# A change to a kernel

A Trainium2 kernel in raw Bass. Each change is traced through the code before it is run; then its result is given, and at the end why.

## The inputs

From the reference program:

~~~python
D_MODEL = 1024
BATCH = 1
SEQ = 256
DEPTH = 2
HEAD_DIM = 128
QBLOCK = 128
A_HEADS = 4
A_KV_RANK = 256
IDX_HEADS = 4
IDX_DIM = 64
DSA_TOPK = 256
B_HEADS = 4
CMP_LEN = 32
CMP_STRIDE = 16
SEL_BLOCK = 64
N_SEL = 8
WINDOW = 512
C_HEADS = 8
NUM_BUCKETS = 32
MAX_DISTANCE = 128
D_FF = 2816
N_EXPERTS = 8
TOP_K = 2
EXPERT_FF = 3584
RMS_EPS = 1e-6
NEG_BIG = -1e30
N_EVEN = (DEPTH + 1) // 2
N_ODD = DEPTH // 2
EVEN_SPLITS = (A_HEADS * HEAD_DIM, A_KV_RANK, IDX_HEADS * IDX_DIM, IDX_DIM, IDX_HEADS,
               B_HEADS * HEAD_DIM, 6 * HEAD_DIM, 3 * B_HEADS)
EVEN_IN = sum(EVEN_SPLITS)
MIX_EVEN = (A_HEADS + B_HEADS) * HEAD_DIM
MIX_ODD = C_HEADS * HEAD_DIM
kernel_name = 'hybrid_dsa_nsa_stickbreak_moe'
_drawn_inputs = setup_inputs
def setup_inputs(seed: int = 0) -> dict:
    key = jax.random.key(seed)
    ks = jax.random.split(key, 32)
    f32 = jnp.float32
    def nrm(k, shape, scale):
        return jax.random.normal(k, shape, f32) * scale
    def gain(k, shape):
        return 1.0 + 0.02 * jax.random.normal(k, shape, f32)
    hd = HEAD_DIM
    return {
        'x': nrm(ks[0], (BATCH, SEQ, D_MODEL), 1.0),
        'rel_bias': nrm(ks[1], (NUM_BUCKETS, A_HEADS + B_HEADS), 0.2),
        'ev_norm_mix': gain(ks[2], (N_EVEN, D_MODEL)),
        'ev_w_in': nrm(ks[3], (N_EVEN, D_MODEL, EVEN_IN), D_MODEL ** -0.5),
        'ev_kv_norm': gain(ks[4], (N_EVEN, A_KV_RANK)),
        'ev_w_uk': nrm(ks[5], (N_EVEN, A_KV_RANK, hd), A_KV_RANK ** -0.5),
        'ev_w_uv': nrm(ks[6], (N_EVEN, A_KV_RANK, hd), A_KV_RANK ** -0.5),
        'ev_cmp_pos': nrm(ks[7], (N_EVEN, 2, CMP_LEN, hd), 0.02),
        'ev_cmp_w1': nrm(ks[8], (N_EVEN, 2, CMP_LEN * hd, hd), (CMP_LEN * hd) ** -0.5),
        'ev_cmp_w2': nrm(ks[9], (N_EVEN, 2, hd, hd), hd ** -0.5),
        'ev_w_out': nrm(ks[10], (N_EVEN, MIX_EVEN, D_MODEL), MIX_EVEN ** -0.5),
        'ev_norm_ffn': gain(ks[11], (N_EVEN, D_MODEL)),
        'ev_w_gate': nrm(ks[12], (N_EVEN, D_MODEL, D_FF), D_MODEL ** -0.5),
        'ev_w_up': nrm(ks[13], (N_EVEN, D_MODEL, D_FF), D_MODEL ** -0.5),
        'ev_w_down': nrm(ks[14], (N_EVEN, D_FF, D_MODEL), D_FF ** -0.5),
        'od_norm_mix': gain(ks[15], (N_ODD, D_MODEL)),
        'od_w_qkv': nrm(ks[16], (N_ODD, D_MODEL, 3 * MIX_ODD), D_MODEL ** -0.5),
        'od_w_out': nrm(ks[17], (N_ODD, MIX_ODD, D_MODEL), MIX_ODD ** -0.5),
        'od_norm_ffn': gain(ks[18], (N_ODD, D_MODEL)),
        'od_w_router': nrm(ks[19], (N_ODD, D_MODEL, N_EXPERTS), D_MODEL ** -0.5),
        'od_w_gate': nrm(ks[20], (N_ODD, N_EXPERTS, D_MODEL, EXPERT_FF), D_MODEL ** -0.5),
        'od_w_up': nrm(ks[21], (N_ODD, N_EXPERTS, D_MODEL, EXPERT_FF), D_MODEL ** -0.5),
        'od_w_down': nrm(ks[22], (N_ODD, N_EXPERTS, EXPERT_FF, D_MODEL), EXPERT_FF ** -0.5),
        'final_norm': gain(ks[23], (D_MODEL,)),
    }
def setup_inputs(seed=0):
    import zlib
    import numpy as np
    out = dict(_drawn_inputs(seed))
    spreads = {}
    factors = {'ev_kv_norm': 8.0,
     'ev_cmp_pos': 4.459,
     'od_norm_ffn': 2.718,
     'final_norm': 8.401,
     'od_norm_mix': 3.641}
    for name, (base, spread) in spreads.items():
        noise = np.random.default_rng([zlib.crc32(name.encode()), seed]).standard_normal(out[name].shape)
        drawn = base * np.exp(spread * noise) if base else spread * noise
        out[name] = __import__('jax').numpy.asarray(drawn.astype(out[name].dtype))
    for name, factor in factors.items():
        out[name] = (out[name] * factor).astype(out[name].dtype)
    return out
~~~

## The kernel

This version passes the check below. Parts that the changes do not touch are left out, as marked.

~~~python
from contextlib import ExitStack
import numpy as np
import concourse.bass as bass
from concourse import mybir
F32 = mybir.dt.float32
F32R = mybir.dt.float32r
ALU = mybir.AluOpType
ACT = mybir.ActivationFunctionType
AX = mybir.AxisListType
P = 128
SEQ = 256
D = 1024
KD = D // P
T = SEQ // P
HD = 128
AH = BH = 4
CH = 8
RANK = 256
IDX_DIM = 64
NB = 32
MAX_DIST = 128
CMP_LEN, CMP_STRIDE = 32, 16
NCMP = (SEQ - CMP_LEN) // CMP_STRIDE + 1
NCP = NCMP + 1
# ... lines 25 to 27 left out
NE = 8
# ... lines 29 to 33 left out
W = 512
# ... lines 35 to 42 left out
UNIT = 2048
R = 6
H = 3
FFN_CHUNKS = [(f, min(W, FF - f)) for f in range(0, FF, W)]
MOE_CHUNKS = [(f, min(W, EFF - f)) for f in range(0, EFF, W)]
def bucket_rows():
    dist = np.arange(SEQ)
    half = NB // 2
# ... lines 51 to 77 left out
def build(nc, x_d, rel_bias, ev_norm_mix, ev_w_in, ev_kv_norm, ev_w_uk, ev_w_uv, ev_cmp_pos, ev_cmp_w1,
          ev_cmp_w2, ev_w_out, ev_norm_ffn, ev_w_gate, ev_w_up, ev_w_down, od_norm_mix, od_w_qkv, od_w_out,
          od_norm_ffn, od_w_router, od_w_gate, od_w_up, od_w_down, final_norm, out_d):
    win = ev_w_in[0].rearrange("(p k) n -> p k n", k=KD)
# ... lines 82 to 89 left out
    U_CMP = len(units)
# ... lines 91 to 93 left out
    U_WO = [0, 0]
    U_WO[0] = len(units)
# ... lines 96 to 114 left out
    U_WO[1] = len(units)
# ... lines 116 to 137 left out
    with ExitStack() as ctx:
        def sb(name, shape, dt=F32):
            return ctx.enter_context(nc.sbuf_tensor(name, shape, dt))
        def sem(name):
            return ctx.enter_context(nc.semaphore(name))
        raw = sb("raw", [P, R, UNIT])
        hi = sb("hi", [P, H, UNIT], F32R)
# ... lines 145 to 151 stand in the diff
        arena_at = nc.sbuf_base
        sb("arena", [P, 2 * KD * SEQ])
        qT = nc.alloc_sbuf_tensor_at("qT", [P, 8, SEQ], F32, offset=arena_at)
        bias_kT = nc.alloc_sbuf_tensor_at("bias_kT", [P, 8, SEQ], F32, offset=arena_at + 4 * KD * SEQ)
        xs_hi = nc.alloc_sbuf_tensor_at("xs_hi", [P, T, D], F32R, offset=arena_at)
        xs_lo = nc.alloc_sbuf_tensor_at("xs_lo", [P, T, D], F32R, offset=arena_at + 4 * KD * SEQ)
# ... lines 158 to 171 stand in the diff
        pos_sb = sb("pos_sb", [CMP_LEN, 2, HD])
        posT = sb("posT", [P, 2, CMP_LEN])
        kv_gain = sb("kv_gain", [P, RANK])
        wr = sb("wr", [P, KD, NE])
        wr_hi = sb("wr_hi", [P, KD, NE], F32R)
        wr_lo = sb("wr_lo", [P, KD, NE], F32R)
# ... lines 178 to 186 stand in the diff
        expsum = sb("expsum", [P, 2, 4])
        inv = sb("inv", [P, 2, 4])
        top8 = sb("top8", [P, 8])
# ... lines 190 to 202 left out
        before = sb("before", [P, P])
        place = sb("place", [P, T, P], F32R)
# ... lines 205 to 208 left out
        ps = ctx.enter_context(nc.psum_tensor("ps", [P, 8, W], F32))
        iqT = kv[:, 0:2 * SEQ].rearrange("p (b s) -> p b s", b=2)
        ikT = kv[:, 2 * SEQ:3 * SEQ]
        akT = kv[:, 3 * SEQ:4 * SEQ]
        skT = kv[:, 4 * SEQ:5 * SEQ]
        wkT = kv[:, 5 * SEQ:6 * SEQ]
# ... lines 215 to 225 stand in the diff
        lo_ready = sem("lo_ready")
        units_used = sem("units_used")
        x_loaded = sem("x_loaded")
        gain_loaded = [sem(f"gain_loaded{i}") for i in range(5)]
        buckets_loaded = sem("buckets_loaded")
        small_loaded = sem("small_loaded")
# ... lines 232 to 243 left out
        bias_flipped = sem("bias_flipped")
        bias_copied = sem("bias_copied")
        bias_masked = sem("bias_masked")
        proj_copied = sem("proj_copied")
# ... lines 248 to 254 left out
        akv_copied = sem("akv_copied")
        idx_done = sem("idx_done")
        idx_relu = sem("idx_relu")
# ... lines 258 to 269 stand in the diff
        logits_ready = sem("logits_ready")
        exps_done = sem("exps_done")
        probs_ready = sem("probs_ready")
# ... lines 273 to 317 left out
        g_hT_ready = sem("g_hT_ready")
        dve_chain = sem("dve_chain")
        act_chain = sem("act_chain")
# ... lines 321 to 329 stand in the diff
        def key_bias(b):
            kind, t = BATCH[b]
            heads = slice(0, AH) if kind == "dsa" else slice(AH, AH + BH)
            if kind == "cmp":
                first = P * (1 - t) + CMP_LEN - 1
                return bias_kT[:, heads, first:first + CMP_STRIDE * (keys(b) - 1) + 1:CMP_STRIDE]
# ... lines 336 to 347 left out
        def unit3(ring, n):
            a, b = shape_of(n)
            return unit(ring, n).rearrange("p (a b) -> p a b", a=a)
# ... lines 351 to 356 left out
        def _(sp):
            for n, (pieces, a, b) in enumerate(units):
                if n >= R:
                    sp.wait_ge(lo_ready, n - R + 1)
                for src, d, cnt in pieces:
                    sp.dma_start(unit3(raw, n)[:, :, d:d + cnt], src).then_inc(raw_landed[n % R], 16)
            with sp.Fori(0, NE) as e:
                for i, (kind, c, q) in enumerate(moe_order):
                    n = U_MOE + i
                    sp.wait_ge(lo_ready, at(n - R + 1, e, PER))
                    if kind == "down":
                        src = moe_down[bass.ds(e, 1), c, :, 2 * q:2 * q + 2, :].rearrange("e p j n -> (e p) j n")
                    else:
                        view = moe_gate if kind == "gate" else moe_up
                        src = view[bass.ds(e, 1), :, 4 * q:4 * q + 4, W * c:W * c + W].rearrange(
                            "e p k f -> (e p) k f")
                    sp.dma_start(unit3(raw, n), src).then_inc(raw_landed[n % R], 16)
            sp.wait_ge(out_ready, T)
            sp.dma_start(out_d[0].rearrange("(t p) d -> p t d", p=P), work[:, 0:T, :]).then_inc(out_stored, 16)
# ... lines 376 to 380 left out
        def _(pool):
            pool.memset(ident[:], 0.0).then_inc(ident_ready, 1)
# ... lines 383 to 396 left out
            pool.dma_start(diag_d, diag_sb[:]).then_inc(diag_stored, 16)
            pool.wait_ge(diag_stored, 16)
            pool.dma_start(hankel, bass.AP(tensor=diag_d.tensor, offset=diag_d.offset,
                                           ap=[[1, P], [SEQ + P, CH], [1, SEQ]])).then_inc(hankel_loaded, 16)
# ... lines 401 to 432 left out
        def _(act):
            chain = [0]
            def link(ins):
                chain[0] += 1
                ins.then_inc(act_chain, 1)
                act.wait_ge(act_chain, chain[0])
# ... lines 439 to 441 left out
            act.dma_start(bucket_sb[:], buckets_d).then_inc(buckets_loaded, 16)
            act.dma_start(pos_sb[:], ev_cmp_pos[0].rearrange("j l d -> l j d")).then_inc(small_loaded, 16)
            act.dma_start(wuk[:], ev_w_uk[0].rearrange("(p k) d -> p k d", k=2)).then_inc(small_loaded, 16)
            act.dma_start(wuv[:], ev_w_uv[0].rearrange("(p k) d -> p k d", k=2)).then_inc(small_loaded, 16)
            act.dma_start(w2[:], ev_cmp_w2[0].rearrange("j p d -> p j d")).then_inc(small_loaded, 16)
            act.dma_start(kv_gain[:], row_to_all(ev_kv_norm[0])).then_inc(small_loaded, 16)
            act.dma_start(wr[:], od_w_router[0].rearrange("(p k) e -> p k e", k=KD)).then_inc(small_loaded, 16)
            act.dma_start(gain[:, 1, :], row_to_all(gains[1])).then_inc(gain_loaded[1], 16)
            done = [0]
            def split(n, e=None):
                act.wait_ge(raw_landed[n % R], at(landed(n), e, 16 * PER // R))
                if n >= H:
                    act.wait_ge(units_used, at(n - H + 1, e, PER))
                act.activation(unit(hi, n), unit(raw, n), ACT.Copy).then_inc(hi_ready, 1)
            def splits_to(n):
                while done[0] < n:
                    split(done[0])
                    done[0] += 1
# ... lines 460 to 473 left out
            act.activation(diag_sb[:], ps[0:CH, 7, 0:SEQ + P], ACT.Copy).then_inc(diag_copied, 1)
            splits_to(H)
            xT_high(0)
            def projected(g, n):
                splits_to(n + 2)
                act.wait_ge(units_used, n)
            projected(0, 2)
            act.activation(iqT, score_psum(0, SEQ)[:, 0:2, :], ACT.Copy).then_inc(proj_copied, 1)
            act.activation(ikT, ps[:, 1, 0:SEQ], ACT.Copy).then_inc(proj_copied, 1)
            projected(1, 4)
            act.activation(qT[:, 0:4, :], score_psum(2, SEQ), ACT.Copy).then_inc(proj_copied, 1)
            for a in range(4):
                act.wait_ge(bias_flipped, a + 1)
                act.activation(bias_kT[:, 2 * a:2 * a + 2, :], ps[:, 4 + a, :].rearrange("p (h s) -> p h s", h=2),
                               ACT.Copy).then_inc(bias_copied, 1)
            projected(2, 6)
            act.activation(tok[:], ps[:, 4:6, :], ACT.Copy).then_inc(proj_copied, 1)
            for i, t in enumerate((1, 0)):
# ... lines 492 to 495 left out
                act.activation(logit_tile(0, n), score_psum(6, n), ACT.Relu, scale=IDX_DIM ** -0.5)\
                    .then_inc(idx_relu, 1)
# ... lines 498 to 501 left out
            act.activation(qT[:, 4:8, :], score_psum(2, SEQ), ACT.Copy).then_inc(proj_copied, 1)
# ... lines 503 to 506 left out
            act.activation(rawT, score_psum(0, SEQ)[:, 0:2, :], ACT.Copy).then_inc(proj_copied, 1)
            act.activation(kv[:, 4 * SEQ:6 * SEQ].rearrange("p (b s) -> p b s", b=2),
                           score_psum(0, SEQ)[:, 2:4, :], ACT.Copy).then_inc(proj_copied, 1)
            act.wait_ge(akv_done, 1)
            act.activation(akT, ps[:, 5, 0:SEQ], ACT.Copy).then_inc(akv_copied, 1)
# ... lines 512 to 526 stand in the diff
                for h in range(4):
                    ins = act.activation(prob_tile(b, n)[:, h, :], logit_tile(b, n)[:, h, :], ACT.Exp,
                                         bias=negmax[:, b % 2, h:h + 1], accum_out=expsum[:, b % 2, h:h + 1])
                ins.then_inc(exps_done, 1)
            def copy_probT(b, n, bank):
                act.wait_ge(probT_done, b + 1)
                if n < P:
                    act.activation(probT[0:n, 0], ps[0:n, bank, :].rearrange("p (h q) -> p h q", h=4),
                                   ACT.Copy).then_inc(probT_copied, 1)
                else:
                    act.activation(probT[:, 0:n // P], ps[:, bank:bank + n // P, :].rearrange("p t (h q) -> p t h q", h=4),
                                   ACT.Copy).then_inc(probT_copied, 1)
            def heads_hi(g, heads, t, bank):
# ... lines 540 to 554 stand in the diff
                total = len(ffn_order(chunks))
                per_c = T * len(chunks)
                def to(n):
                    n = min(n, total)
                    if e is None:
                        splits_to(first + n)
# ... lines 561 to 570 left out
                for c, (g_end, u_end, d_end) in enumerate(ends):
                    w = chunks[c][1]
                    to(g_end + 2)
                    act.wait_ge(units_used, at(first + g_end, e, PER))
# ... lines 575 to 593 left out
            for g in range(6):
                splits_to(U_QKV + 2 * g + 4)
                act.wait_ge(units_used, U_QKV + 2 * g + 2)
                if g < 2:
                    act.activation(qT[:, 4 * g:4 * g + 4, :], score_psum(2 * g, SEQ), ACT.Copy, scale=SCALE)\
                        .then_inc(proj_copied, 1)
                elif g < 4:
                    act.activation(bias_kT[:, 4 * g - 8:4 * g - 4, :], score_psum(2 * g, SEQ), ACT.Copy)\
                        .then_inc(proj_copied, 1)
                else:
                    act.activation(v1[:, :, W * (g - 4):W * (g - 4) + W], ps[:, 2 * g - 8:2 * g - 6, :], ACT.Copy)\
                        .then_inc(proj_copied, 1)
            splits_to(U_WO[1] + H)
            def sigmoids(b):
# ... lines 608 to 612 left out
                act.activation(logit_tile(b, n), zt, ACT.Sigmoid, scale=-1.0).then_inc(rest_ready, 1)
# ... lines 614 to 616 left out
            for b in range(NSTICK):
# ... lines 618 to 621 left out
                act.wait_ge(pv_done, NBATCH + b + 1)
# ... lines 623 to 625 left out
            act.activation(wr_hi[:], wr[:], ACT.Copy).then_inc(wr_hi_ready, 1)
            xT_high(3)
            act.activation(xs_hi[:], work[:, 0:T, :], ACT.Copy).then_inc(xs_hi_ready, 1)
            for t in range(T):
                act.wait_ge(router_max, t + 1)
                act.activation(rexp[:, t], rlog[:, t, 0:NE], ACT.Exp, bias=rneg[:, t:t + 1]).then_inc(router_exp, 1)
            def gathered_high(e=None):
                for b in range(2):
                    act.wait_ge(gathered, at(b + 1 if e is None else b + 3, e, 2))
                    act.activation(xg_hi[:, 4 * b:4 * b + 4, :], ps[:, 2 + b, :].rearrange("p (k s) -> p k s", k=4),
                                   ACT.Copy).then_inc(xg_hi_ready, 1)
            def y_high(e=None):
                act.wait_ge(units_used, at(U_MOE if e is not None else U_MOE + NE * PER, e, PER))
                act.activation(y_hi, ps[:, 0:2, :].rearrange("p a n -> p (a n)"), ACT.Copy).then_inc(y_hi_ready, 1)
            fits = few(act)
            with act.If(fits):
                gathered_high()
                with act.Fori(0, NE) as e:
# ... lines 644 to 650 left out
                    for c, (g_end, u_end, d_end) in enumerate(GB):
                        to(g_end + 2)
                        act.wait_ge(units_used, at(U_MOE + g_end, e, PER))
                        if c:
                            act.wait_ge(g_h_done, at(c, e, NC))
                        act.activation(work[:, 0, 0:W], ps[:, 4 + 2 * c % 3, :], ACT.Silu).then_inc(g_silu_done, 1)
                        to(u_end + 2)
                        if c == 2:
                            act.wait_ge(placeT_done, at(1, e, 1))
                            act.activation(placeT[:], ps[:, 2, 0:SEQ], ACT.Copy).then_inc(placeT_ready, 1)
# ... lines 661 to 672 left out
        def _(dve):
            chain = [0]
            def link(ins):
                chain[0] += 1
                ins.then_inc(dve_chain, 1)
                dve.wait_ge(dve_chain, chain[0])
# ... lines 679 to 683 left out
            def splits_to(n):
                while done[0] < n:
                    split(done[0])
                    done[0] += 1
# ... lines 688 to 696 left out
            def norm(i, vcount):
                rms(i, lambda t: x[:, t, :], D, 0, vcount)
                dve.wait_ge(gain_loaded[i], 16)
                for t in range(T):
                    dve.scalar_tensor_tensor(out=work[:, t, :], in0=x[:, t, :], scalar=stat[:, 2 + t:3 + t],
                                             in1=gain[:, i % 2, :], op0=ALU.mult, op1=ALU.mult)\
                        .then_inc(xs_ready if i < 4 else out_ready, 1)
            def xT_low(i):
                for b in range(4):
                    dve.wait_ge(xT_hi_ready, 4 * i + b + 1)
                    dst = xT_lo[:, 2 * b:2 * b + 2, :]
# ... lines 708 to 713 stand in the diff
            splits_to(2)
            xT_low(0)
            splits_to(4)
# ... lines 717 to 722 stand in the diff
            for t in range(T):
                link(dve.tensor_tensor_reduce(work[:, 1, RANK * t:RANK * t + RANK], tok[:, t, 0:RANK],
                                              tok[:, t, 0:RANK], 1.0, 0.0, ALU.mult, ALU.add, stat[:, 4 + t:5 + t]))
            dve.tensor_scalar(stat[:, 4:6], stat[:, 4:6], 1.0 / RANK, EPS, ALU.mult, ALU.add).then_inc(var_ready, 1)
            def index_sum(i, t):
                n = P * (t + 1)
                dve.wait_ge(idx_relu, i + 1)
# ... lines 730 to 738 left out
            def top_keys(i, t):
                n = P * (t + 1)
                dve.wait_ge(idx_masked, i + 1)
                src = iscore[:, t, 0:n]
                for r in range(TOPK // 8):
                    link(dve.max(top8[:], src))
                    link(dve.match_replace(topw[:, 0:n], top8[:], src, TAKEN))
                    src = topw[:, 0:n]
                link(dve.tensor_tensor(iscore[:, t, 0:n], topw[:, 0:n], iscore[:, t, 0:n], ALU.is_equal))
# ... lines 748 to 750 left out
            link(dve.reciprocal(stat[:, 6:8], stat[:, 6:8]))
            dve.wait_ge(small_loaded, 16 * 6)
            for t in range(T):
# ... lines 754 to 791 stand in the diff
                dve.wait_ge(scores_done, b + 1)
                lt = logit_tile(b, n)
                link(dve.scalar_tensor_tensor(out=lt, in0=score_psum(2 * (b % 2), n), scalar=SCALE, in1=key_bias(b),
                                              op0=ALU.mult, op1=ALU.add))
                if kind == "dsa":
# ... lines 797 to 811 left out
            def heads_lo(i, heads, t, bank):
                dve.wait_ge(oT_hi_ready, i + 1)
                dve.tensor_tensor(xT_lo[:, heads, P * t:P * t + P], ps[:, bank, :].rearrange("p (h q) -> p h q", h=4),
                                  xT_hi[:, heads, P * t:P * t + P].bitcast(F32), ALU.subtract).then_inc(oT_ready, 1)
            dve.wait_ge(bias_masked, 1)
# ... lines 817 to 831 stand in the diff
                    dve.wait_ge(units_used, U_WO[layer] + 2 * n + 2)
                    for t in range(T):
                        xs = x[:, t, W * n:W * n + W]
                        link(dve.tensor_tensor(xs, xs, ps[:, 2 * n + t, :], ALU.add))
            add_out(0)
            splits_to(U_FFN + H - 1)
            norm(1, 3)
            xT_low(1)
            def ffn(chunks, first, e=None, cbase=0):
# ... lines 841 to 858 left out
                for c, (g_end, u_end, d_end) in enumerate(ends):
# ... lines 860 to 864 left out
                    dve.wait_ge(units_used, at(first + u_end, e, PER))
                    for t in range(T):
# ... lines 867 to 870 left out
                        dve.tensor_tensor(work[:, 1, W * t:W * t + w], work[:, 0, W * t:W * t + w],
                                          ps[:, 4 + (4 * c + 2 + t) % 3, 0:w], ALU.mult).then_inc(h_done, 1)
# ... lines 873 to 876 left out
                dve.wait_ge(units_used, at(first + total, e, PER))
# ... lines 878 to 895 left out
            def sticks(b):
                t, g = STICK[b]
                n = P * (t + 1)
                if b >= 2:
                    dve.wait_ge(probT_done, NBATCH + b - 1)
# ... lines 901 to 908 left out
                dve.tensor_tensor(pt, beta, pt, ALU.mult).then_inc(sticks_done, 1)
# ... lines 910 to 962 left out
            def add_scattered(i, e=None):
                first = 0 if e is not None else 4 * NE
# ... lines 965 to 976 left out
            with dve.If(fits):
                make_place()
                gathered_low()
                with dve.Fori(0, NE) as e:
# ... lines 981 to 987 left out
                    for c, (g_end, u_end, d_end) in enumerate(GB):
# ... lines 989 to 1007 left out
                        dve.tensor_tensor(hT_lo[:, :, 0:P], ps[:, 7, :].rearrange("p (j q) -> p j q", q=P),
                                          hT_hi[:, :, 0:P].bitcast(F32), ALU.subtract).then_inc(g_hT_ready, 1)
# ... lines 1010 to 1021 left out
        def _(pe):
            used = [0]
            def take(n, e=None):
                pe.wait_ge(lo_ready, at(n + 1, e, PER))
            def three(out, s_hi, s_lo, m_hi, m_lo, start, stop):
                pe.matmul(out, s_hi, m_hi, start=start, stop=False, skip_group_check=True)
                pe.matmul(out, s_hi, m_lo, start=False, stop=False, skip_group_check=True)
                return pe.matmul(out, s_lo, m_hi, start=False, stop=stop, skip_group_check=True)
            def project_T(first, blocks, bank, extra=None):
                for q in range(2):
                    n = first + q
                    take(n)
                    wh, wl = unit3(hi, n), unit3(lo, n)
# ... lines 1035 to 1048 left out
                    ins.then_inc(units_used, 1)
            def project(first, banks):
                for q in range(2):
                    n = first + q
                    take(n)
                    wh, wl = unit3(hi, n), unit3(lo, n)
# ... lines 1055 to 1059 left out
                    ins.then_inc(units_used, 1)
            def transpose_x(i):
                pe.wait_ge(xs_ready, 2 * i + 2)
                for b in range(4):
                    for k in range(2):
                        for t in range(T):
                            o = k * SEQ + t * P
                            ins = pe.transpose(ps[:, b, o:o + P], work[:, t, 2 * b + k::KD], ident[:])
                    ins.then_inc(xT_done, 1)
                pe.wait_ge(xT_ready, 4 * i + 4)
            pe.wait_ge(buckets_loaded, 32)
            pe.matmul(ps[0:CH, 7, 0:SEQ + P], rel_sb[:], bucket_sb[:], start=True, stop=True).then_inc(diag_done, 1)
# ... lines 1072 to 1081 stand in the diff
                                    start=True, stop=True)
                ins.then_inc(bias_flipped, 1)
            pe.wait_ge(bias_copied, 4)
            project(4, (4, 5))
            pe.wait_ge(proj_copied, 2)
            for i, t in enumerate((1, 0)):
                n = P * (t + 1)
                if i:
                    pe.wait_ge(idx_relu, i)
# ... lines 1091 to 1096 left out
            pe.wait_ge(proj_copied, 3)
# ... lines 1098 to 1106 left out
            pe.wait_ge(small_loaded, 16 * 6)
            for k in range(2):
                pe.matmul(ps[:, 5, 0:SEQ], wuk[:, k, :], latT[:, k, :], start=(k == 0), stop=(k == 1))
            for t in range(T):
                for k in range(2):
# ... lines 1112 to 1141 stand in the diff
                if b >= 2:
                    pe.wait_ge(logits_ready, b - 1)
                kT = {"dsa": akT, "sel": skT, "win": wkT, "cmp": ckT}[kind]
                out = score_psum(2 * (b % 2), n)
                for h in range(4):
                    hq = h if kind == "dsa" else AH + h
                    ins = pe.matmul(out[:, h, :], qT[:, hq, P * t:P * t + P], kT[:, 0:n], start=True, stop=True)
                ins.then_inc(scores_done, 1)
            def transpose_probs(b, b_tile, n, bank):
                for c in range(max(n // P, 1)):
                    m = min(n, P)
                    for h in range(4):
                        ins = pe.transpose(ps[0:m, bank + c, P * h:P * h + P], prob_tile(b_tile, n)[:, h, P * c:P * c + m],
                                           ident[:])
# ... lines 1156 to 1161 stand in the diff
                pe.wait_ge(probs_ready, b + 1)
# ... lines 1163 to 1169 stand in the diff
                for c in range(max(n // P, 1)):
                    m = min(n, P)
# ... lines 1172 to 1180 stand in the diff
                    project(U_WO[layer] + 2 * n, (2 * n, 2 * n + 1))
            project_out(0)
            transpose_x(1)
            def ffn(chunks, first, e=None, cbase=0):
# ... lines 1185 to 1187 left out
                def bank_free(c, i):
# ... lines 1189 to 1191 left out
                    pc, pi = gi // 4, gi % 4
                    pe.wait_ge(silu_done if pi < 2 else h_done, at(T * (cbase + pc) + pi % 2 + 1, e, per_c))
                def gate_or_up(c, base, i0, start_n):
                    w = chunks[c][1]
                    nk = UNIT // w
                    for q in range(cu[c][0]):
                        n = first + start_n + q
                        take(n, e)
                        wh, wl = unit3(hi, n), unit3(lo, n)
# ... lines 1201 to 1209 left out
                        ins.then_inc(units_used, 1)
# ... lines 1211 to 1220 left out
                def down(c, start_n):
                    w = chunks[c][1]
                    pe.wait_ge(hT_ready, at(T * (cbase + c) + T, e, per_c))
                    for q in range(cu[c][1]):
                        n = first + start_n + q
                        take(n, e)
                        wh, wl = unit3(hi, n), unit3(lo, n)
# ... lines 1228 to 1236 left out
                        ins.then_inc(units_used, 1)
# ... lines 1238 to 1253 left out
            pe.wait_ge(proj_copied, 9)
            project(U_QKV + 8, (0, 1))
            project(U_QKV + 10, (2, 3))
            def stick_scores(b):
                t, g = STICK[b]
                n = P * (t + 1)
                if b == 0:
                    pe.wait_ge(proj_copied, 11)
# ... lines 1262 to 1270 left out
            for b in range(NSTICK):
# ... lines 1272 to 1285 left out
                for h in range(4):
                    hd = 4 * g + h
                    for c in range(n // P):
                        ins = pe.matmul(ps[:, 2 + b % 2, P * h:P * h + P], v1[:, c, HD * hd:HD * hd + HD],
                                        probT[:, c, h, :], start=(h == 0 and c == 0), stop=(h == 3),
                                        skip_group_check=True)
# ... lines 1292 to 1323 left out
            def scatter(i, e=None):
                first = 0 if e is not None else 4 * NE
# ... lines 1326 to 1335 left out
            with pe.If(fits):
                gather()
                with pe.Fori(0, NE) as e:
                    def columns(c, base, which):
# ... lines 1340 to 1343 left out
                        for q in range(2):
                            n = U_MOE + base + q
                            take(n, e)
                            wh, wl = unit3(hi, n), unit3(lo, n)
# ... lines 1348 to 1352 left out
                    def rows(c, base):
                        pe.wait_ge(g_hT_ready, at(c + 1, e, NC))
                        for q in range(2):
                            n = U_MOE + base + q
                            take(n, e)
                            wh, wl = unit3(hi, n), unit3(lo, n)
# ... lines 1359 to 1408 left out
~~~

## The check

Each version is built for the chip and then run in the instruction-level simulator with its race detector on. The run must end, and the outputs must be finite and agree with the reference within bounds. A version can fail by a data race, a semaphore race, a deadlock, NaN or inf, wrong values, a read of memory that it has not written, or a refusal by the build. The simulator fills memory that was never written with NaN and refuses most reads of bytes that still belong to an earlier tile.

## Change 1, to the kernel above

~~~diff
--- before.py
+++ after.py
@@ -145,7 +145,10 @@
         lo = sb("lo", [P, H, UNIT], F32R)
         x = sb("x", [P, T, D])
         work = sb("work", [P, 4, D])
+        probT_at = nc.sbuf_base
         probT = sb("probT", [P, T, 4, P])
+        bucket_sb = nc.alloc_sbuf_tensor_at("bucket_sb", [NB, SEQ + P], F32, offset=probT_at)
+        diag_sb = nc.alloc_sbuf_tensor_at("diag_sb", [CH, SEQ + P], F32, offset=probT_at + 4 * (SEQ + P))
         xT_hi = sb("xT_hi", [P, KD, SEQ], F32R)
         xT_lo = sb("xT_lo", [P, KD, SEQ], F32R)
         gain = sb("gain", [P, 2, D])
@@ -158,14 +161,15 @@
         kv = sb("kv", [P, 9 * SEQ])
         tok = sb("tok", [P, T, W])
         latT = sb("latT", [P, T, SEQ])
+        hT_at = nc.sbuf_base
         hT_hi = sb("hT_hi", [P, 4, SEQ], F32R)
         hT_lo = sb("hT_lo", [P, 4, SEQ], F32R)
+        sb("blk_tail", [P, P])
+        blk = nc.alloc_sbuf_tensor_at("blk", [P, 4 * CMP_LEN * NCP + P], F32R, offset=hT_at)
         iscore = sb("iscore", [P, T, SEQ])
         ident = sb("ident", [P, P])
         flip = sb("flip", [P, P])
-        bucket_sb = sb("bucket_sb", [NB, SEQ + P])
         rel_sb = sb("rel_sb", [NB, CH])
-        diag_sb = sb("diag_sb", [CH, SEQ + P])
         wuk = sb("wuk", [P, 2, HD])
         wuv = sb("wuv", [P, 2, HD])
         w2 = sb("w2", [P, 2, HD])
@@ -178,9 +182,8 @@
         small = sb("small", [P, T, 16])
         gates = sb("gates", [P, T, 12])
         stat = sb("stat", [P, 8])
-        hid = sb("hid", [P, 2, NCP])
-        hid2 = sb("hid2", [P, 2, NCP])
-        hid3 = sb("hid3", [P, 2, NCP])
+        hid = sb("hid", [NCP, 2 * HD])
+        hidT = sb("hidT", [P, 2, NCP])
         ckT = sb("ckT", [P, NCP])
         cv = sb("cv", [NCP, HD])
         negmax = sb("negmax", [P, 2, 4])
@@ -215,11 +218,16 @@
         av = kv[:, 6 * SEQ:7 * SEQ].rearrange("p (t d) -> p t d", t=T)
         rawT = kv[:, 7 * SEQ:9 * SEQ].rearrange("p (j s) -> p j s", j=2)
         v1 = kv[:, 0:T * D].rearrange("p (t d) -> p t d", t=T)
-        blk_hi, blk_lo = (h[:].rearrange("p j s -> p (j s)").rearrange("p (j l n) -> p j l n", j=2, n=NCP)
-                          for h in (hT_hi, hT_lo))
+        hid2, hid3 = latT[0:NCP, 0, :], latT[0:NCP, 1, :]
+        def blk_part(part, j):
+            first = (2 * part + j) * CMP_LEN * NCP
+            return blk[:, first:first + CMP_LEN * NCP]
+        def blk_window(part, j, place):
+            first = ((2 * part + j) * CMP_LEN + place) * NCP
+            return blk[:, first:first + P]
         xg_hi, xg_lo = (h[:, 0:4, :].rearrange("p a (b s) -> p (a b) s", s=P) for h in (xT_hi, xT_lo))
         y_hi, y_lo = (h[:, 4:8, :].rearrange("p a s -> p (a s)") for h in (xT_hi, xT_lo))
-        topw = work[:, 3, 0:SEQ]
+        topw = rawT[:, 0, :]
         hankel = work[:, 2:4, :].rearrange("p a (b s) -> p (a b) s", s=SEQ)
         raw_landed = [sem(f"raw_landed{i}") for i in range(R)]
         hi_ready = sem("hi_ready")
@@ -258,12 +266,15 @@
         idx_summed = sem("idx_summed")
         idx_masked = sem("idx_masked")
         pos_done = sem("pos_done")
+        pos_copied = sem("pos_copied")
         blk_made = sem("blk_made")
         blk_hi_ready = sem("blk_hi_ready")
         blk_ready = sem("blk_ready")
         gelu_arg = sem("gelu_arg")
         gelu_exp = sem("gelu_exp")
         hid_ready = sem("hid_ready")
+        hidT_done = sem("hidT_done")
+        hidT_copied = sem("hidT_copied")
         ckv_done = sem("ckv_done")
         ckv_copied = sem("ckv_copied")
         scores_done = sem("scores_done")
@@ -321,9 +332,13 @@
         out_ready = sem("out_ready")
         out_stored = sem("out_stored")
         block = ctx.enter_context(nc.Block())
-        BATCH = [("dsa", 0), ("dsa", 1), ("sel", 0), ("win", 0), ("cmp", 0), ("sel", 1), ("win", 1), ("cmp", 1)]
-        GROUP = [0, 1, 2, 2, 2, 3, 3, 3]
+        BATCH = [("dsa", 0), ("sel", 0), ("win", 0), ("dsa", 1), ("sel", 1), ("win", 1), ("cmp", 0), ("cmp", 1)]
+        GROUP = [0, 2, 2, 1, 3, 3, 2, 3]
         NBATCH = len(BATCH)
+        def opens(b):
+            return GROUP[b] not in GROUP[:b]
+        def closes(b):
+            return GROUP[b] not in GROUP[b + 1:]
         def keys(b):
             kind, t = BATCH[b]
             return P * (t + 1) if kind != "cmp" else (NCMP - CMP_STRIDE // 2 if t == 0 else NCMP)
@@ -512,15 +527,8 @@
             act.activation(av, ps[:, 5, SEQ:W].rearrange("p (t d) -> p t d", t=T), ACT.Copy).then_inc(akv_copied, 1)
             for j in range(2):
                 act.wait_ge(blk_made, j + 1)
-                act.activation(blk_hi[:, j], work[:, 1, W * j:W * j + W].rearrange("p (l n) -> p l n", n=NCP),
-                               ACT.Copy).then_inc(blk_hi_ready, 1)
-            splits_to(U_WO[0])
-            act.wait_ge(gelu_arg, 1)
-            act.activation(hid3[:], hid2[:], ACT.Exp, scale=-2.0 * (2.0 / np.pi) ** 0.5).then_inc(gelu_exp, 1)
-            act.wait_ge(ckv_done, 1)
-            act.activation(ckT[:, 0:NCMP], ps[:, 4, 0:NCMP], ACT.Copy).then_inc(ckv_copied, 1)
-            act.activation(cv[0:NCMP, :], ps[0:NCMP, 5, 0:HD], ACT.Copy).then_inc(ckv_copied, 1)
-            splits_to(U_WO[0] + H)
+                act.activation(blk_part(0, j), work[:, 1, W * j:W * j + W], ACT.Copy).then_inc(blk_hi_ready, 1)
+            splits_to(U_CMP + 3)
             def exps(b):
                 act.wait_ge(logits_ready, b + 1)
                 n = keys(b)
@@ -540,15 +548,30 @@
                 act.activation(xT_hi[:, heads, P * t:P * t + P], ps[:, bank, :].rearrange("p (h q) -> p h q", h=4),
                                ACT.Copy).then_inc(oT_hi_ready, 1)
             exps(0)
+            splits_to(U_CMP + 4)
             exps(1)
+            splits_to(U_CMP + 5)
             for b in range(NBATCH):
                 copy_probT(b, keys(b), 4)
-                g = GROUP[b]
-                if b + 1 == NBATCH or GROUP[b + 1] != g:
+                if b == 3:
+                    act.wait_ge(ckv_done, 1)
+                    act.activation(ckT[:, 0:NCMP], ps[:, 7, 0:NCMP], ACT.Copy).then_inc(ckv_copied, 1)
+                    act.activation(cv[0:NCMP, :], ps[0:NCMP, 7, HD:2 * HD], ACT.Copy).then_inc(ckv_copied, 1)
+                if closes(b):
+                    g = GROUP[b]
                     act.wait_ge(pv_done, b + 1)
                     heads_hi(g, slice(4 * (g // 2), 4 * (g // 2) + 4), g % 2, 6 + g % 2)
                 if b + 2 < NBATCH:
                     exps(b + 2)
+                if b < 2:
+                    splits_to(U_CMP + 6 + b)
+                if b == 1:
+                    act.wait_ge(gelu_arg, 1)
+                    act.activation(hid3, hid2, ACT.Exp, scale=-2.0 * (2.0 / np.pi) ** 0.5).then_inc(gelu_exp, 1)
+                if b == 2:
+                    act.wait_ge(hidT_done, 1)
+                    act.activation(hidT[:], ps[:, 7, 2 * HD:2 * HD + 2 * NCP].rearrange("p (j n) -> p j n", j=2),
+                                   ACT.Copy).then_inc(hidT_copied, 1)
             splits_to(U_FFN + H - 1)
             def ffn(chunks, first, e=None, cbase=0):
                 pos, ends = [0], bounds(chunks)
@@ -708,6 +731,7 @@
                     dve.tensor_tensor(dst, ps[:, b, :].rearrange("p (k s) -> p k s", k=2),
                                       xT_hi[:, 2 * b:2 * b + 2, :].bitcast(F32), ALU.subtract).then_inc(xT_ready, 1)
             dve.memset(root[:], 1.0)
+            dve.memset(blk[:, 4 * CMP_LEN * NCP:].bitcast(F32), 0.0)
             dve.memset(ones[:], 1.0).then_inc(ones_ready, 1)
             dve.wait_ge(x_loaded, 16)
             norm(0, 1)
@@ -717,6 +741,8 @@
             dve.wait_ge(proj_copied, 2)
             link(dve.tensor_copy(small[:], ps[:, 1, SEQ:SEQ + 32].rearrange("p (t n) -> p t n", t=T)))
             dve.tensor_scalar(small[:, :, 0:4], small[:, :, 0:4], 0.5, None, ALU.mult).then_inc(small_copied, 1)
+            dve.wait_ge(pos_done, 1)
+            dve.tensor_copy(posT[:], ps[:, 6, 0:2 * CMP_LEN].rearrange("p (j l) -> p j l", j=2)).then_inc(pos_copied, 1)
             splits_to(8)
             dve.wait_ge(proj_copied, 4)
             dve.wait_ge(xT_done, 4)
@@ -754,38 +780,35 @@
                 dve.scalar_tensor_tensor(out=tok[:, t, 0:RANK], in0=tok[:, t, 0:RANK], scalar=stat[:, 6 + t:7 + t],
                                          in1=kv_gain[:], op0=ALU.mult, op1=ALU.mult).then_inc(lat_ready, 1)
             splits_to(10)
-            dve.wait_ge(bias_flipped, 4)
-            top_keys(0, 1)
-            splits_to(12)
-            top_keys(1, 0)
-            dve.wait_ge(pos_done, 1)
-            link(dve.tensor_copy(posT[:], ps[:, 7, 0:2 * CMP_LEN].rearrange("p (j l) -> p j l", j=2)))
-            dve.wait_ge(proj_copied, 7)
+            dve.wait_ge(pos_copied, 1)
+            dve.wait_ge(proj_copied, 6)
             half = CMP_STRIDE
             for j in range(2):
-                blk = work[:, 1, W * j:W * j + W].rearrange("p (l n) -> p l n", n=NCP)
+                both = work[:, 1, W * j:W * j + W].rearrange("p (l n) -> p l n", n=NCP)
                 src = rawT[:, j, :].rearrange("p (n l) -> p l n", l=half)
-                dve.memset(blk[:, :, NCMP:NCP], 0.0)
+                dve.memset(both[:, :, NCMP:NCP], 0.0)
                 for a in range(2):
-                    ins = dve.tensor_tensor(blk[:, half * a:half * a + half, 0:NCMP], src[:, :, a:a + NCMP],
+                    ins = dve.tensor_tensor(both[:, half * a:half * a + half, 0:NCMP], src[:, :, a:a + NCMP],
                                             posT[:, j, half * a:half * a + half].unsqueeze(2)
                                             .broadcast_to([P, half, NCMP]), ALU.add)
                 ins.then_inc(blk_made, 1)
             for j in range(2):
                 dve.wait_ge(blk_hi_ready, j + 1)
-                dve.tensor_tensor(blk_lo[:, j], work[:, 1, W * j:W * j + W].rearrange("p (l n) -> p l n", n=NCP),
-                                  blk_hi[:, j].bitcast(F32), ALU.subtract).then_inc(blk_ready, 1)
-            splits_to(U_WO[0])
-            dve.wait_ge(units_used, U_WO[0])
-            link(dve.tensor_copy(hid[:], ps[:, 7, 64:64 + 2 * NCP].rearrange("p (j n) -> p j n", j=2)))
-            link(dve.tensor_tensor(hid2[:], hid[:], hid[:], ALU.mult))
-            link(dve.tensor_scalar(hid2[:], hid2[:], 0.044715, 1.0, ALU.mult, ALU.add))
-            dve.tensor_tensor(hid2[:], hid2[:], hid[:], ALU.mult).then_inc(gelu_arg, 1)
-            dve.wait_ge(gelu_exp, 1)
-            link(dve.tensor_scalar(hid3[:], hid3[:], 1.0, None, ALU.add))
-            link(dve.reciprocal(hid3[:], hid3[:]))
-            dve.tensor_tensor(hid[:], hid[:], hid3[:], ALU.mult).then_inc(hid_ready, 1)
-            splits_to(U_WO[0] + H)
+                dve.tensor_tensor(blk_part(1, j), work[:, 1, W * j:W * j + W], blk_part(0, j).bitcast(F32),
+                                  ALU.subtract).then_inc(blk_ready, 1)
+            splits_to(U_CMP + 3)
+            dve.wait_ge(blk_made, 2)
+            top_keys(1, 0)
+            def gelu():
+                dve.wait_ge(units_used, U_CMP + 4)
+                link(dve.tensor_copy(hid[:], ps[0:NCP, 7, 0:2 * HD]))
+                link(dve.tensor_tensor(hid2, hid[:], hid[:], ALU.mult))
+                link(dve.tensor_scalar(hid2, hid2, 0.044715, 1.0, ALU.mult, ALU.add))
+                dve.tensor_tensor(hid2, hid2, hid[:], ALU.mult).then_inc(gelu_arg, 1)
+                dve.wait_ge(gelu_exp, 1)
+                link(dve.tensor_scalar(hid3, hid3, 1.0, None, ALU.add))
+                link(dve.reciprocal(hid3, hid3))
+                dve.tensor_tensor(hid[:], hid[:], hid3, ALU.mult).then_inc(hid_ready, 1)
             def logits(b):
                 kind, t = BATCH[b]
                 n = keys(b)
@@ -817,15 +840,22 @@
             dve.wait_ge(gates_masked, 1)
             logits(0)
             logits(1)
+            splits_to(U_CMP + 4)
             normalise(0)
+            top_keys(0, 1)
+            splits_to(U_CMP + 5)
             for b in range(NBATCH):
                 if b + 1 < NBATCH:
                     normalise(b + 1)
                 if b + 2 < NBATCH:
                     logits(b + 2)
                 g = GROUP[b]
-                if b + 1 == NBATCH or GROUP[b + 1] != g:
+                if closes(b):
                     heads_lo(g, slice(4 * (g // 2), 4 * (g // 2) + 4), g % 2, 6 + g % 2)
+                if b < 2:
+                    splits_to(U_CMP + 6 + b)
+                if b == 1:
+                    gelu()
             def add_out(layer):
                 for n in range(2):
                     splits_to(min(U_WO[layer] + 2 * n + 4, U_MOE))
@@ -1072,10 +1102,16 @@
             pe.wait_ge(ident_ready, 2)
             transpose_x(0)
             project_T(0, 3, 0, (384, 16))
+            pe.wait_ge(small_loaded, 16 * 6)
+            for j in range(2):
+                ins = pe.transpose(ps[:, 6, CMP_LEN * j:CMP_LEN * j + CMP_LEN], pos_sb[:, j, :],
+                                   ident[0:CMP_LEN, 0:CMP_LEN])
+            ins.then_inc(pos_done, 1)
             project_T(2, 4, 2)
             pe.wait_ge(hankel_loaded, 16)
             pe.wait_ge(flip_ready, 2)
             pe.wait_ge(diag_copied, 1)
+            pe.wait_ge(pos_copied, 1)
             for a in range(4):
                 for h in range(2):
                     ins = pe.matmul(ps[:, 4 + a, SEQ * h:SEQ * h + SEQ], flip[:], hankel[:, 2 * a + h, :],
@@ -1112,30 +1148,32 @@
                     ins = pe.matmul(ps[:, 5, SEQ + HD * t:SEQ + HD * t + HD], latT[:, k, P * t:P * t + P], wuv[:, k, :],
                                     start=(k == 0), stop=(k == 1))
             ins.then_inc(akv_done, 1)
-            pe.wait_ge(small_loaded, 16 * 6)
-            pe.wait_ge(idx_relu, 2)
-            for j in range(2):
-                ins = pe.transpose(ps[:, 7, CMP_LEN * j:CMP_LEN * j + CMP_LEN], pos_sb[:, j, :],
-                                   ident[0:CMP_LEN, 0:CMP_LEN])
-            ins.then_inc(pos_done, 1)
-            for j in range(2):
-                pe.wait_ge(blk_ready, j + 1)
-                for q in range(2):
-                    n = U_CMP + 2 * j + q
-                    take(n)
-                    wh, wl = unit3(hi, n), unit3(lo, n)
-                    for l in range(16):
-                        ins = three(ps[:, 7, 64 + NCP * j:64 + NCP * j + NCP], wh[:, l, :], wl[:, l, :],
-                                    blk_hi[:, j, 16 * q + l, :], blk_lo[:, j, 16 * q + l, :],
-                                    q == 0 and l == 0 and j == 0, q == 1 and l == 15)
-                    ins.then_inc(units_used, 1)
-            pe.wait_ge(hid_ready, 1)
             pe.wait_ge(akv_copied, 2)
-            pe.matmul(ps[:, 4, 0:NCMP], w2[:, 0, :], hid[:, 0, 0:NCMP], start=True, stop=True)
-            pe.matmul(ps[0:NCMP, 5, 0:HD], hid[:, 1, 0:NCMP], w2[:, 1, :], start=True, stop=True)\
-                .then_inc(ckv_done, 1)
-            pe.wait_ge(ckv_copied, 2)
             pe.wait_ge(proj_copied, 7)
+            def compress(i):
+                if i == 0:
+                    pe.wait_ge(blk_ready, 2)
+                    pe.wait_ge(idx_relu, 2)
+                j, q = i // 2, i % 2
+                take(U_CMP + i)
+                wh, wl = unit3(hi, U_CMP + i), unit3(lo, U_CMP + i)
+                for l in range(16):
+                    place = 16 * q + l
+                    ins = three(ps[:, 7, HD * j:HD * j + HD], blk_window(0, j, place), blk_window(1, j, place),
+                                wh[:, l, :], wl[:, l, :], i == 0 and l == 0, q == 1 and l == 15)
+                ins.then_inc(units_used, 1)
+            def transpose_hidden():
+                pe.wait_ge(hid_ready, 1)
+                for j in range(2):
+                    first = 2 * HD + NCP * j
+                    ins = pe.transpose(ps[:, 7, first:first + NCP], hid[:, HD * j:HD * j + HD], ident[0:NCP, 0:NCP])
+                ins.then_inc(hidT_done, 1)
+            def compressed():
+                pe.wait_ge(hidT_copied, 1)
+                pe.matmul(ps[:, 7, 0:NCMP], w2[:, 0, :], hidT[:, 0, 0:NCMP], start=True, stop=True)
+                pe.matmul(ps[0:NCMP, 7, HD:2 * HD], hidT[:, 1, 0:NCMP], w2[:, 1, :], start=True, stop=True)\
+                    .then_inc(ckv_done, 1)
+                pe.wait_ge(ckv_copied, 2)
             def scores(b):
                 kind, t = BATCH[b]
                 n = keys(b)
@@ -1156,6 +1194,8 @@
                 ins.then_inc(probT_done, 1)
             scores(0)
             scores(1)
+            compress(0)
+            compress(1)
             for b in range(NBATCH):
                 kind, t = BATCH[b]
                 n, g = keys(b), GROUP[b]
@@ -1163,7 +1203,9 @@
                 transpose_probs(b, b, n, 4)
                 if b + 2 < NBATCH:
                     scores(b + 2)
-                first = b == 0 or GROUP[b - 1] != g
+                first = opens(b)
+                if b == 3:
+                    compressed()
                 if first and g >= 2:
                     pe.wait_ge(oT_ready, g - 1)
                 pe.wait_ge(probT_copied, b + 1)
@@ -1172,9 +1214,12 @@
                     val = {"dsa": av[:, c, :], "sel": tok[:, c, RANK:RANK + HD],
                            "win": tok[:, c, RANK + HD:W], "cmp": cv[0:min(m, NCMP), :]}[kind]
                     ins = pe.matmul(ps[:, 6 + g % 2, :], val, probT[0:m, c].rearrange("p h q -> p (h q)"),
-                                    start=(first and c == 0), stop=(b + 1 == NBATCH or GROUP[b + 1] != g),
-                                    skip_group_check=True)
+                                    start=(first and c == 0), stop=closes(b), skip_group_check=True)
                 ins.then_inc(pv_done, 1)
+                if b < 2:
+                    compress(b + 2)
+                if b == 2:
+                    transpose_hidden()
             def project_out(layer):
                 pe.wait_ge(oT_ready, 4 * layer + 4)
                 for n in range(2):
~~~

### Trace

1. Hunks in order.
- probT region: `bucket_sb` and `diag_sb` now overlay `probT`.
- hT region: `blk` overlays `hT_hi`, `hT_lo` and `blk_tail`.
- `hid` becomes [16, 256], `hidT` is new, and `hid2`/`hid3` become views of `latT`.
- `topw` moves from `work[:, 3]` to `rawT[:, 0, :]`.
- Semaphores `pos_copied`, `hidT_done`, `hidT_copied` are added.
- `BATCH`/`GROUP` are reordered, with `opens`/`closes`.
- ACT: the gelu exp, the ck/cv copies and some of the splits move into the batch loop.
- DVE: tail memset, early `posT` copy, `top_keys` moved, `gelu()` deferred.
- PE: position transposes go to bank 6 early; `compress`, `transpose_hidden`, `compressed` use bank 7.

2. Sizes. NCMP = 15 and NCP = 16. `blk` has 4*32*16 + 128 = 2176 words = 8704 B. The two hT tensors give 8192 B and `blk_tail` 512 B, in total 8704 B, an exact fit. `bucket_sb` takes 1536 B and `diag_sb` ends at 3072 B, within the 4096 B of `probT`. The other declarations shrink more than they grow, so space is no question.

3. Can `probT` be written while the bias data is still read? `bucket_sb` is read by the diag matmul. `diag_sb` is read by a DMA on which the pool waits (`diag_stored, 16`) before it issues the hankel load. PE waits `hankel_loaded` before the flips. The first `probT` write waits `probT_done` 1, later on PE. Ordered.

4. Position transposes. PE waits `small_loaded, 16 * 6`; six DMAs feed that semaphore (pos, wuk, wuv, w2, kv_gain, wr), so 96 is the full count. Output is `ps[:, 6, 0:64]`. The neighbours use banks 0, 1 and then 2, 3; diag uses 7. The flips into bank 6 wait `pos_copied`, which DVE reaches after `proj_copied` 2. ACT reaches that with units 0 and 1, and DVE had already split to 4. No cycle. `posT` is read after DVE's own wait on `pos_copied`.

5. Is `proj_copied` 6 enough for `rawT`? The printed increments are iqT 1, ikT 2, qT 3, tok 4, qT[4:8] 5, rawT 6, kv 7. Layer 1 agrees (8, 9, then waits on 9 and 11). It covers `rawT`.

6. Block data. `both` in `work[:, 1]` has flat order (l n), and `blk_part` copies 512 words. ACT waits `blk_made` j+1 and DVE waits `blk_hi_ready` j+1. The part offsets are 0, 512, 1024, 1536. The window of part 0, j 0, place 31 is 496..624, reaching into j 1. The last window starts at (3*32+31)*16 = 2032 and ends at 2160. Are all those bytes written? `compress(0)` waits `blk_ready` 2, so all four parts are done, and 2048..2176 is set by the memset, earlier on DVE's queue, which is strict FIFO. Rows 16..127 of the output hold sums over neighbouring places; they are finite and unread, since the copy takes `ps[0:NCP, 7, 0:2 * HD]`.

7. Is the memset legal? It writes zeros through `.bitcast(F32)` into an F32R tensor that later feeds matmuls. The Trainium skill does not say whether a builder check covers such a producer. Zero is the same value in either format. This remains a small doubt about the build.

8. Operand roles. `three(out, s_hi, s_lo, m_hi, m_lo)` now has the windows stationary [128, 128] and `wh[:, l, :]` moving [128, 128]. The product is hidden [n, d], matching `hid`'s new layout. The start flag is set only at i = 0, l = 0. The Trainium skill's PSUM page says a first matmul clears the bits of the whole bank over its quadrants; j = 1 therefore overwrites columns 128..255 at its first matmul and adds afterwards. Nothing else touches bank 7 between the four units: batch 0 and batch 1 values go to bank 6, the transposes to 4, and scores to 0..3. Earlier bank 7 readers are covered by `idx_relu` 2 and `bias_copied` 4.

9. `top_keys`. `top_keys(1, 0)` overwrites `rawT[:, 0]` after `dve.wait_ge(blk_made, 2)`. Only DVE reads `rawT`. `top_keys(0, 1)` comes after logits(0) and (1), which are dsa t=0 and sel t=0; dsa t=1 is batch 3, whose logits run in trip b = 1. The mask is ready. The removed `bias_flipped` wait guarded `work[:, 3]` against hankel; no write to that row remains at that point. The definitions of `logit_tile` and `prob_tile` are left out, but exps still follow `bias_masked` through the logits.

10. Groups. GROUP = [0,2,2,1,3,3,2,3]. Group 0 is b=0 and group 1 is b=3. Group 2 is b=1,2,6 (bank 6), and group 3 is b=4,5,7 (bank 7). Closings come in order 0, 1, 2, 3, so `oT_hi_ready` and `oT_ready` counts match g+1. At b=1 PE waits `oT_ready` 1, so bank 6 has been read. At b=4 it waits 2, so bank 7 has been read. Start flags fall at b = 0, 1, 3, 4 and stops at 0, 3, 6, 7. Group 2 stays open over b = 3..5 with bank 6 untouched.

11. Deadlock, with U_CMP = 10 and U_WO[0] = 14. Both split to 13; split(12) needs units_used 10, reached after the projections. PE runs scores 0, 1 and compress 0, 1, giving 12. ACT: exps(0), split(13) needs 11; exps(1), split(14) needs 12. DVE matches these. At b=0 PE does PV(0) and compress(2), giving 13. ACT's split(15) needs 13, after heads_hi. DVE does heads_lo(0) before that split, so PE's `oT_ready` 1 is met. At b=1 compress(3) gives 14 and needs lo_ready 14, done. ACT's exps(3) needs logits(3), which DVE issues before its split. split(16) needs 14.

12. Gelu. DVE waits units_used 14; ACT waits `gelu_arg` after split(16) and answers; DVE sets `hid_ready`. probs_ready 3 came from normalise(2), before gelu, so PE runs b=2. There `transpose_hidden` follows PV(2), while ACT does exps(4) before waiting `hidT_done`; logits(4) needs only scores(4), issued earlier. At b=3 `compressed()` waits `hidT_copied`; ACT does copy_probT(3), then waits `ckv_done`. PE issues the PV(3) wait later. No cycle.

13. Hidden data. `latT` was last read by the akv matmuls, before the compress increments that DVE waits for. `hid2`/`hid3` are written before each read, with links. The hidden transposes fill columns 256..287 of bank 7 on 128 partitions. `compressed` writes 0:15 and rows 0:15 of 128:256, after DVE and ACT have read. Its second start clears bits only. PV(3) in bank 7 waits `ckv_copied` 2. ckT is first used by scores(6), issued at b=4.

14. Weighing. The overlays, counts, banks and the split schedule all close. The riskiest new access is the 128-column window over neighbouring block data and the tail, closed by `pe.wait_ge(blk_ready, 2)` and the tail memset. The left-out tile helpers and the bitcast memset leave some doubt. The forecast is that the version passes.

Verdict before the run: it passes the check (chance of passing: 82 in 100).

### Result

The version passed the check.

## Why change 1 passed

A near version read memory that it had not written, or went out of bounds:

~~~text
RuntimeError: Attempt to read data for sbuf tensor blk_55 (id: 28) accessed memory that's potentially conflicting with
  - blk_tail (line 140, 
~~~

From that version to this one:

~~~diff
--- before.py
+++ after.py
@@ -165,5 +165,5 @@
         hT_hi = sb("hT_hi", [P, 4, SEQ], F32R)
         hT_lo = sb("hT_lo", [P, 4, SEQ], F32R)
-        blk_tail = sb("blk_tail", [P, P])
+        sb("blk_tail", [P, P])
         blk = nc.alloc_sbuf_tensor_at("blk", [P, 4 * CMP_LEN * NCP + P], F32R, offset=hT_at)
         iscore = sb("iscore", [P, T, SEQ])
@@ -732,5 +732,5 @@
                                       xT_hi[:, 2 * b:2 * b + 2, :].bitcast(F32), ALU.subtract).then_inc(xT_ready, 1)
             dve.memset(root[:], 1.0)
-            dve.memset(blk_tail[:], 0.0)
+            dve.memset(blk[:, 4 * CMP_LEN * NCP:].bitcast(F32), 0.0)
             dve.memset(ones[:], 1.0).then_inc(ones_ready, 1)
             dve.wait_ge(x_loaded, 16)
~~~

The delicate access is the last stationary windows of `compress`. For part 1, j 1, place 31, `blk_window` starts at 2032 and takes 128 words, to 2160, while the four parts end at 2048. The surplus comes from the tail, which `dve.memset(blk[:, 4 * CMP_LEN * NCP:].bitcast(F32), 0.0)` zeroes through 2176. That line is early on DVE's queue; PE takes the `compress` units only after `pe.wait_ge(blk_ready, 2)`, incremented later by DVE.

The near version zeroed the same 512 bytes per partition as `blk_tail[:]`. Its message says a read of `blk` "accessed memory that's potentially conflicting with" `blk_tail`. The deciding rule comes from the message: the simulator refuses most reads of bytes written through one allocation when they are read through another that overlays it. Here `sb("blk_tail", [P, P])` only reserves space, and writer and reader both use `blk`. The other overlaid names, `hT_hi` and `hT_lo`, have no printed write before `compress`; the one printed write to them, to `hT_lo`, is in the later expert loop. The message names no instruction; the reading one is likely a `compress` matmul. On a chip the two memsets would zero the same bytes (not run).

The extra output rows 16 to 127 are never used: `gelu` copies `ps[0:NCP, 7, 0:2 * HD]`.

The trace in hindsight. The forecast was right. Step 6 decided it: it followed the windows to 2160 and found the memset covering 2048 to 2176. It closed on the bytes and never asked under which allocation they were written, which is what separates the near version. Recounted: 8704 bytes for `blk`, `proj_copied` 6 for `rawT`, splits 13 to 16 needing 11 to 14, starts at batches 0, 1, 3, 4. Step 7's doubt about the F32 view of an F32R tensor is settled for this build and simulator. Step 9 partly rested on left-out tile helpers when it said no write to the old scratch row remained.

To carry over. When a buffer is overlaid on others at a fixed offset and read past its real data, check that the padding is written before the read and through the same allocation that is read, because this checker rejects most reads across overlaid names even when the bytes are initialised.
